# A change to a kernel

A Trainium2 kernel in raw Bass. Each change is traced through the code before it is run; then its result is given, and at the end why.

## The inputs

From the reference program:

~~~python
D_MODEL = 1024
BATCH = 1
SEQ = 256
DEPTH = 2
N_MIXERS = 3
GRID_W = 64
Q_BLOCK = 128
EPS = 1e-6
D_FF = 2816
FFN_RES = 0.5
DIFF_HEAD_DIM = 64
DIFF_HEADS = D_MODEL // (2 * DIFF_HEAD_DIM)
ROPE_THETA = 500000.0
ROPE_DIMS = DIFF_HEAD_DIM // 4
NA_HEAD_DIM = 64
NA_HEADS = D_MODEL // NA_HEAD_DIM
NA_WIN_H = 8
NA_WIN_W = 16
GQA_HEAD_DIM = 64
GQA_Q_HEADS = D_MODEL // GQA_HEAD_DIM
GQA_KV_HEADS = GQA_Q_HEADS // 4
AXIAL_THETA = 10000.0
N_A = len(range(0, DEPTH, N_MIXERS))
N_B = len(range(1, DEPTH, N_MIXERS))
N_C = len(range(2, DEPTH, N_MIXERS))
DEPTH_2 = 1
HEAD_DIM = 64
N_MOBA_HEADS = 8
N_FOX_HEADS = 8
MOBA_WIDTH = N_MOBA_HEADS * HEAD_DIM
FOX_WIDTH = N_FOX_HEADS * HEAD_DIM
MOBA_BLOCK = 256
MOBA_TOPK = 3
Q_CHUNK = 128
ROPE_DIM = HEAD_DIM // 4
D_FF_2 = 11 * D_MODEL // 4
CONV_WIDTH = 3
NORM_EPS = 1e-6
N_BRANCH = 2
NEG_INF = -1e30
IN_SPLITS = (MOBA_WIDTH, MOBA_WIDTH, MOBA_WIDTH, FOX_WIDTH, FOX_WIDTH, FOX_WIDTH, N_FOX_HEADS, N_BRANCH * D_MODEL)
def setup_inputs(seed=0):
    out = dict(first_inputs(seed))
    for name, value in second_inputs(seed + 1).items():
        if name != "x":
            out[name + "_2"] = value
    return out
def setup_inputs(seed=0):
    import zlib
    import numpy as np
    out = dict(_drawn_inputs(seed))
    spreads = {}
    factors = {'attn_norm_g_2': 8.0,
     'b_forget_2': 8.0,
     'b_gate_2': 5.538,
     'moba_q_norm_g_2': 8.0,
     'moba_k_norm_g_2': 8.0,
     'fox_q_norm_g_2': 8.0,
     'fox_k_norm_g_2': 8.0,
     'ffn_norm_g_2': 6.829,
     'ffn_conv_b_2': 8.0}
    for name, (base, spread) in spreads.items():
        noise = np.random.default_rng([zlib.crc32(name.encode()), seed]).standard_normal(out[name].shape)
        drawn = base * np.exp(spread * noise) if base else spread * noise
        out[name] = __import__('jax').numpy.asarray(drawn.astype(out[name].dtype))
    for name, factor in factors.items():
        out[name] = (out[name] * factor).astype(out[name].dtype)
    return out
~~~

## The kernel

This version passes the check below. Parts that the changes do not touch are left out, as marked.

~~~python
from contextlib import ExitStack
import concourse.bass as bass
from concourse import mybir
F32 = mybir.dt.float32
F32R = mybir.dt.float32r
ALU = mybir.AluOpType
ACT = mybir.ActivationFunctionType
AX_X = mybir.AxisListType.X
P = 128
S = 256
NT = S // P
D = 1024
KT = D // P
F = 2816
FC = 256
NCH = F // FC
FT = F // P
RING = 6
DMA2 = 32
UP = KT // 2
EPS = 1e-6
LAM_INIT = 0.8 - 0.6 * 1.0
HD = 64
GW = 64
GR = S // GW
NAH = 16
MASKED = -1e30
TAPS = 3
NAP = 16
SPLIT = (0, 1, 3, 4, 5, 7, 8, 11)
XB = [sum(8 if q in SPLIT or q == 6 else 4 for q in range(r)) for r in range(12)]
TB = [4 * r - (4 if r > 6 else 0) for r in range(13)]
SB = [0] + [4 * r - 4 - (4 if r > 6 else 0) for r in range(1, 13)]
NW = (0, 32, 96, 128)
C_ID, C_ROPE, C_CAUS, C_TRI, C_HEAD, C_END = 0, 128, 192, 320, 832, 840
C_WIN, C_ALL = C_END, C_END + 512
B_ATTN, B_FFN, B_SUB, B_CONV, B_END = 0, 8, 16, 17, 17 + 4 * 22
def build(nc, x, norm_g, ffn1_wg, ffn1_wu, ffn1_wd, ffn2_wg, ffn2_wu, ffn2_wd, diff_w_in, diff_w_out,
          diff_lambda, diff_subln, na_w_in, na_w_out, na_rpb, attn_norm_g_2, w_in_2, b_forget_2,
          b_gate_2, moba_q_norm_g_2, moba_k_norm_g_2, fox_q_norm_g_2, fox_k_norm_g_2,
          w_branch_moba_2, w_branch_fox_2, w_out_2, ffn_norm_g_2, w_ffn_up_2, ffn_conv_w_2,
          ffn_conv_b_2, w_ffn_down_2, const_pack, out):
    ctx = ExitStack()
    with ctx:
        def sb(name, shape, dt=F32):
            return ctx.enter_context(nc.sbuf_tensor(name, shape, dt))
        def sem(name):
            return ctx.enter_context(nc.semaphore(name))
        raw = sb("raw", [P, RING, 2, 512])
        whi = sb("whi", [P, RING, 2, 512], F32R)
        wlo = sb("wlo", [P, RING, 2, 512], F32R)
        h = sb("h", [P, NT, D])
        xhi = sb("xhi", [P, KT, S], F32R)
        xlo = sb("xlo", [P, KT, S], F32R)
        thi = sb("thi", [P, 2, S], F32R)
        tlo = sb("tlo", [P, 2, S], F32R)
        qkv = sb("qkv", [P, NT, 3 * D])
        qo = sb("qo", [P, 2 * KT * S])
        qT = qo[:, 0:KT * S].rearrange("p (k s) -> p k s", s=S)
        kT = sb("kT", [P, KT, S])
        osb = qo[:, KT * S:].rearrange("p (t c) -> p t c", t=NT)
        kT1 = qo[:, KT * S:].rearrange("p (k s) -> p k s", s=S)
        sqa = sb("sqa", [P, D])
        aux = sb("aux", [P, 8192])
        gpost = sb("gpost", [P, D])
        ex = sb("ex", [P, 3, 2, S])
        aT = sb("aT", [P, 2, 4, P])
        cst = sb("cst", [P, C_END])
        rowsA = sqa[0:96, 0:P]
        rowsB = sqa[0:B_END, P:2 * P]
        o_sb = qkv[:, :, 0:D]
        gA = sb("gA", [P, 96])
        gB = sb("gB", [P, B_END])
        qkg = sb("qkg", [P, 4, HD])
        lamv = sb("lamv", [P, 4, HD])
        lamp = sb("lamp", [P, 2, HD])
        lam = sb("lam", [P, 8])
        nh = sb("nh", [P, 32])
        ssx = sb("ssx", [P, NT])
        rx = sb("rx", [P, NT])
        ssy = sb("ssy", [P, NT, 2])
        ry = sb("ry", [P, NT])
        sso = sb("sso", [P, NT, 32])
        ro = sb("ro", [P, NT, 32])
        nmx = sb("nmx", [P, 2, 2])
        rs = sb("rs", [P, NT, 16])
        ri = sb("ri", [P, NT, 16])
        wf = sb("wf", [P, KT, 8])
        wfx = sb("wfx", [P, KT, 16], F32R)
        bfg = sb("bfg", [P, 8])
        lf = sb("lf", [P, 3, NT, 8])
        lf4 = aux[:, 6144:6144 + NT * P].rearrange("p (t c) -> p t c", t=NT)
        cB = aux[:, 6144 + S:6144 + 2 * S]
        cH = thi[:, 0]
        cL = thi[:, 1]
        cR = [(xhi, xlo)[hd // 4][:, UP + hd % 4] for hd in range(8)]
        wgt = sb("wgt", [P, 2])
        cw = sb("cw", [P, 4, 2])
        ident = cst[:, C_ID:C_ID + P]
        rope = cst[:, C_ROPE:C_ROPE + 64].rearrange("p (t c) -> p t c", t=NT)
        caus = cst[:, C_CAUS:C_CAUS + P]
# ... lines 102 to 107 stand in the diff
        cv2 = qkv[:, 1, 1024:1536].rearrange("p (f c) -> p f c", f=2)
        nab = aux[:, 0:4096].rearrange("p (a w k) -> p a w k", a=8, w=4)
        win = aux[:, 4096:4608].rearrange("p (w k) -> p w k", w=4)
        vwin = aux[:, 4096:8192].rearrange("p (w c) -> p w c", w=4)
        qB = qo[:].rearrange("p (a w k) -> p a w k", a=8, w=4)
        exw = ex[:].rearrange("p b c (q k) -> p (b c) q k", q=2)
        aTw = aT[:].rearrange("p b (d q) k -> p b d q k", d=2)[:, :, 0]
        gates = aux[:, 0:4096].rearrange("p (t c) -> p t c", t=NT)
        bgate = aux[:, 4096:6144]
        head_row = cst[:, C_HEAD:C_HEAD + 8]
        sq4 = [sqa[:]] + [qT[:, 4 * i:4 * i + 4, :].rearrange("p k c -> p (k c)") for i in range(2)] + [sqa[:]]
        thiB, tloB = xhi[:, KT - 2:KT], xlo[:, KT - 2:KT]
        junk = ex[:].rearrange("p a b c -> p (a b c)")[:, 0:D]
        pad = qT[0:64, 0:2, :].rearrange("p k c -> p (k c)")[:, 0:508].rearrange("p (j x) -> p j x", j=4)
        padx = qT[0:64, 2:4, :].rearrange("p k c -> p (k c)")[:, 0:508]
        ps = ctx.enter_context(nc.psum_tensor("ps", [P, 8, 512], F32))
        Y, Z = 0, 4
        scratch = nc.dram_tensor("rpb_scratch", (64, 508), F32, kind="Internal").ap()
        s_dma = [sem(f"unit_landed{i}") for i in range(RING)]
        s_hi = sem("hi_done")
        s_lo = sem("lo_done")
        s_used = sem("unit_used")
        s_cst = sem("ident_landed")
        s_cst2 = sem("consts_landed")
        s_rowsB = sem("rowsB_landed")
        s_yt = sem("y_bank_done")
        s_x = [sem(f"x_landed{i}") for i in range(3)]
        s_rows = sem("first_rows_landed")
        s_rowsA = sem("other_rows_landed")
        s_nh = sem("half_exponent_set")
        s_gT = sem("gains_transposed")
        s_gev = sem("gains_ready")
        s_gp = sem("post_gain_landed")
        s_src = sem("xt_source_ready")
        s_tr = sem("xt_transposed")
        s_xh = sem("xt_hi")
        s_xl = sem("xt_lo")
        s_ssx = sem("pre_norm_sum")
        s_rx = sem("pre_norm_rstd")
        s_si = sem("silu_done")
        s_hc = sem("hidden_ready")
        s_ht = sem("hidden_transposed")
        s_hth = sem("hidden_hi")
        s_htl = sem("hidden_lo")
        s_ssy = sem("post_norm_sum")
        s_ry = sem("post_norm_rstd")
        s_qa = sem("chunk_evac_act")
        s_qv = sem("chunk_evac_dve")
        s_qr = sem("qkv_ready")
        s_qt = sem("qk_transposed")
        s_qta = sem("qT_ready")
        s_ktv = sem("kT_ready")
        s_kta = sem("kT1_ready")
        s_kz = sem("kT_rest_zero")
        s_sc = sem("scores_done")
        s_mx = sem("max_done")
        s_ex = sem("exp_done")
        s_a = sem("probs_ready")
        s_at = sem("probs_transposed")
        s_ate = sem("probsT_ready")
        s_pv = sem("pv_done")
        s_sq = sem("head_squares")
        s_ss = sem("head_sums")
        s_ro = sem("head_rstd")
        s_v = sem("dve_step")
        s_p = sem("pool_step")
        s_pad = sem("pad_set")
        s_rp = sem("rpb_landed")
        s_scr = sem("scratch_written")
        s_win = sem("window_mask_landed")
        s_ilv = sem("rpb_interleaved")
        s_vw = [sem(f"window_values_landed{i}") for i in range(4)]
        s_qtd = sem("qT_second_head_ready")
        s_qte = sem("qT_first_head_ready")
        s_nab = sem("bias_landed")
        s_nar = sem("bias_ready")
        s_lam = sem("lambda_landed")
        s_lsum = sem("lambda_sums")
        s_lexp = sem("lambda_exp")
        s_b2 = sem("block2_small_landed")
# ... lines 188 to 212 left out
        def bank(b, t=0, w=2):
# ... lines 214 to 223 left out
        def hi(act, n0, it=0):
            if isinstance(it, int) and n0 + RING * it >= N_UNITS:
                return
            s = slot(n0)
            act.wait_ge(s_dma[s], DMA2 * (n0 // RING + 1) + DMA2 * it)
            act.wait_ge(s_used, n0 + 1 + RING * it)
            nc.scalar.copy(whi[:, s], raw[:, s]).then_inc(s_hi, 1)
        def lo(dve, n0, it=0):
            if isinstance(it, int) and n0 + RING * it >= N_UNITS:
                return
            s = slot(n0)
            dve.wait_ge(s_hi, n0 + 1 + RING * it)
            nc.vector.tensor_tensor(wlo[:, s], raw[:, s], whi[:, s].bitcast(F32), ALU.subtract).then_inc(s_lo, 1)
# ... lines 237 to 367 left out
        def last_rows(pe, n0, acts, base, ready=None):
# ... lines 369 to 454 left out
        def next_act(act, r, gain, q, last):
# ... lines 456 to 459 left out
            hi(act, last - 1 + RING)
            pre_act(act, q, 1)
            hi(act, last + RING)
        def post_act(act, q, yt, last, factor, r, gain, nq):
            for idx in range(4):
                t, i = idx // 2, idx % 2
                if idx == 2:
                    hi(act, last - 2 + RING)
# ... lines 468 to 486 left out
        def next_dve(dve, r, gain, last):
# ... lines 488 to 490 left out
            for j in range(2):
                lo(dve, last - 1 + j + RING)
        def post_dve(dve, steps, q, last, r, gain):
            dve.wait_ge(s_gp, 16 * (q + 1))
            for t in range(NT):
                cols = [slice(0, 512), slice(512, 1024)]
                for i in range(2):
                    dve.wait_ge(s_ssy, 4 * q + 2 * t + i + 1)
                    steps.done(nc.vector.tensor_tensor(osb[:, t, cols[i]], ps[:, Y + 2 * t + i], gpost[:, cols[i]], ALU.mult))
                dve.wait_ge(s_ry, 2 * q + t + 1)
                for i in range(2):
                    nc.vector.scalar_tensor_tensor(out=h[:, t, cols[i]], in0=osb[:, t, cols[i]], scalar=ry[:, t:t + 1],
                                                   in1=h[:, t, cols[i]], op0=ALU.mult, op1=ALU.add).then_inc(s_src, 1)
                if t == 0:
                    lo(dve, last - 2 + RING)
                    split_dve(dve, r, gain, 0, 0)
            next_dve(dve, r, gain, last)
        def chunks(eng, n0, body):
            with eng.Fori(0, NCH - 2) as it:
                body(it)
            body(NCH - 2)
        def gu_unit(sp, n0, it, j, c, wg, wu):
            def parts(dst):
                return [(dst[:, :, 0:FC], wg.rearrange("(k p) f -> p k f", p=P)[:, 2 * j:2 * j + 2, bass.ds(c * FC, FC)]),
                        (dst[:, :, FC:2 * FC], wu.rearrange("(k p) f -> p k f", p=P)[:, 2 * j:2 * j + 2, bass.ds(c * FC, FC)])]
            load(sp, n0, it, parts)
        def down_unit(sp, n0, it, w, row):
            def parts(dst):
                return [(dst[:, i], w[bass.ds(row, P), i * 512:(i + 1) * 512]) for i in range(2)]
            load(sp, n0, it, parts)
        def ffn_sp(sp, n0, wg, wu, wd, gain=None, after=None):
            for j in range(UP):
                gu_unit(sp, n0 + j, 0, j, 0, wg, wu)
                if after is not None:
                    after(j)
            with sp.Fori(0, NCH - 1) as it:
                for j in range(UP):
                    gu_unit(sp, n0 + 4 + j, it, j, it + 1, wg, wu)
                for j in range(2):
                    down_unit(sp, n0 + 8 + j, it, wd, it * FC + j * P)
            if gain is not None:
                post_gain(sp, gain)
            for j in range(2):
                down_unit(sp, n0 + 64 + j, 0, wd, (NCH - 1) * FC + j * P)
        def gate_up(pe, n0, it, units=range(UP)):
            for j in units:
                col_unit(pe, n0 + j, it, j, [Z, Z + 1])
        def ffn_pe_with(pe, f, n0, r, turn, early=False, nr=None, mid=None):
            b = 2 * NCH * f
            if mid is None:
                first_chunk(pe, n0, r)
            else:
                first_of_all(pe, n0, mid)
            gate_up(pe, n0 + 4, 0, range(2))
            turn(0)
            gate_up(pe, n0 + 4, 0, range(2, UP))
            def body(it, start):
                pe.wait_ge(s_htl, b + 2 * it + 2)
                row_unit(pe, n0 + 8, it, thi[:, 0], tlo[:, 0], Y, start, False)
                turn(it + 1)
                row_unit(pe, n0 + 9, it, thi[:, 1], tlo[:, 1], Y, False, False)
            body(0, True)
            if not early:
                with pe.Fori(1, NCH - 2) as it:
                    gate_up(pe, n0 + 4, it)
                    body(it, False)
                gate_up(pe, n0 + 4, NCH - 2)
                pe.wait_ge(s_htl, b + 2 * NCH - 2)
                row_unit(pe, n0 + 8, NCH - 2, thi[:, 0], tlo[:, 0], Y, False, False)
                turn(NCH - 1)
                held_rows(pe, [(n0 + 63, thi[:, 1], tlo[:, 1], None)] +
                          [(n0 + 64 + j, thiB[:, j], tloB[:, j], (s_htl, b + 2 * NCH - 1 + j)) for j in range(2)], Y, nr)
                return
            with pe.Fori(1, NCH - 1) as it:
                gate_up(pe, n0 + 4, it)
                body(it, False)
            if early:
                keep_warm(pe, 6, ps[:, Z, 0:P])
            pe.wait_ge(s_htl, b + 2 * NCH - 1)
            last_rows(pe, n0 + 64, [(thi[:, j], tlo[:, j]) for j in range(2)], Y, (s_htl, b + 2 * NCH))
        def rows_used(eng, n0, c, j):
            if isinstance(c, int) and c == 0:
                return
            eng.wait_ge(s_used, used(n0 + 8 + j) - RING + RING * c)
        def ffn_pe(pe, f, n0, r, nr, mid=None):
# ... lines 576 to 581 stand in the diff
                                                  hs[:, t, j * P:(j + 1) * P], ident)
                ins.then_inc(s_ht, 1)
            ffn_pe_with(pe, f, n0, r, hidden_t, nr=nr, mid=mid)
        def ffn_act(act, f, n0, r):
            b = NCH * f
            LAST = NCH - 1
            def swish(last, base=Z):
                act.wait_ge(s_used, used(last))
                for t in range(NT):
                    nc.scalar.activation(silu[:, t], ps[:, base + t, 0:FC], ACT.Silu, scale=rx[:, t:t + 1]).then_inc(s_si, 1)
            def hidden(c, j):
                if j == 0:
                    act.wait_ge(s_ht, b + c + 1)
                if isinstance(c, int) and c == LAST:
# ... lines 596 to 602 stand in the diff
            for j in range(1, UP):
                hi(act, n0 + RING + j)
            hidden(0, 0)
            hidden(0, 1)
            def body(it):
                for j in range(3):
# ... lines 609 to 618 stand in the diff
            def gated(c, base=Z):
                for t in range(NT):
                    dve.wait_ge(s_si, 2 * b + 2 * c + t + 1)
                    nc.vector.scalar_tensor_tensor(out=hs[:, t], in0=ps[:, base + t, FC:2 * FC], scalar=rx[:, t:t + 1],
                                                   in1=silu[:, t], op0=ALU.mult, op1=ALU.mult).then_inc(s_hc, 1)
            def hidden(c, j):
                dve.wait_ge(s_hth, 2 * b + 2 * c + j + 1)
                if isinstance(c, int) and c == NCH - 1:
# ... lines 627 to 649 stand in the diff
                for j in range(UP):
                    load(sp, n0 + UP * c + j, 0, lambda dst: [
                        (dst[:, i], w[(2 * j + i) * P:(2 * j + i + 1) * P, c0:c0 + 512]) for i in range(2)])
        def part_sp(sp, n0, w, cols=(0, 1)):
            for c, half in enumerate(cols):
                for j in range(2):
                    load(sp, n0 + 2 * c + j, 0, lambda dst: [
                        (dst[:, i], w[(2 * j + i) * P:(2 * j + i + 1) * P, half * 512:(half + 1) * 512]) for i in range(2)])
        def proj_sp(sp, n0, w, cols=(0, 1), late=None):
            part_sp(sp, n0, w, cols)
            for j in range(UP, KT):
                down_unit(sp, n0 + j, 0, w, j * P)
                if j == 6 and late is not None:
                    late()
        def chunk_bank(e, t, m=0):
            if m == 1 and e == 5:
                return Y + 2 * t
            return (Y if e == 0 else Z + 2 * (e % 2)) + t
        def chunk_pe(pe, m, n0, e, units):
            if e >= 2:
                pe.wait_ge(s_qa, 6 * m + e - 1)
                pe.wait_ge(s_qv, 6 * m + e - 1)
            for j in units:
                col_unit(pe, n0 + UP * e + j, 0, j, [chunk_bank(e, t, m) for t in range(NT)])
        def tops_act(act, n0, units=range(UP)):
            for j in units:
                hi(act, n0 + RING + j)
        def tops_dve(dve, n0, units=range(UP)):
            for j in units:
                lo(dve, n0 + RING + j)
        def evac_act(act, m, n0, e, r, order):
            act.wait_ge(s_used, used(n0 + UP * e + 3))
            if e == 0:
                act.wait_ge(s_rx, r + 1)
            nc.scalar.activation(qkv[:, 0, order[e] * 512:(order[e] + 1) * 512], ps[:, chunk_bank(e, 0, m)], ACT.Copy,
                                 scale=rx[:, 0:1]).then_inc(s_qa, 1)
        def evac_dve(dve, m, n0, e, r, order):
            dve.wait_ge(s_used, used(n0 + UP * e + 3))
            if e == 0:
                dve.wait_ge(s_rx, r + 1)
            nc.vector.tensor_scalar(qkv[:, 1, order[e] * 512:(order[e] + 1) * 512], ps[:, chunk_bank(e, 1, m)],
                                    rx[:, 1:2], None, ALU.mult).then_inc(s_qv, 1)
        def part_unit(pe, n0, r, u, half, banks, ii=(0, 1), stop=False):
            pe.wait_ge(s_lo, RING + n0 + u + 1)
            j, s = u % 2, slot(n0 + u)
            pe.wait_ge(s_xl, XB[r] + (2 * j + 2 if r == 6 else 2 * half + 2))
            for i in ii:
                k = UP * half + 2 * j + i
                last = mm3([ps[:, b] for b in banks], xhi[:, k], xlo[:, k], s, i, j == 0 and i == 0, stop and j == 1 and i == 1)
            if ii[-1] == 1:
                last.then_inc(s_used, 1)
        def part_quarter(pe, n0, r, u, at):
            pe.wait_ge(s_lo, RING + n0 + u + 1)
            j, s, i, t = u % 2, slot(n0 + u), at // 2, at % 2
            pe.wait_ge(s_xl, XB[r] + 2 * j + i + 1)
            k, c, o = 2 * j + i, slice(t * P, (t + 1) * P), ps[:, Y + 2 * t]
            nc.tensor.matmul(o, xhi[:, k, c], whi[:, s, i], start=k == 0, stop=False)
            nc.tensor.matmul(o, xhi[:, k, c], wlo[:, s, i], start=False, stop=False)
            last = nc.tensor.matmul(o, xlo[:, k, c], whi[:, s, i], start=False, stop=False)
            if at == 3:
                last.then_inc(s_used, 1)
        def end_rows(pe, n0, r, nr):
            pe.wait_ge(s_xl, XB[r] + (5 if r == 6 else 4))
            row_unit(pe, n0 + 4, 0, xhi[:, 4], xlo[:, 4], Y, False, False)
            held_rows(pe, [(n0 + j, xhi[:, j], xlo[:, j], (s_xl, XB[r] + j + 1) if r == 6 else None) for j in (5, 6, 7)], Y, nr)
        IN_ORDER = [0, 1, 2, 3, 4, 5]
        B2_ORDER = [0, 1, 3, 4, 2, 5]
        TASKS = [(p, t) for p in range(8) for t in range(NT)]
        NTASK = len(TASKS)
        NEX = 3
        NEXW = 6
        def qk_cols(kind, p):
            if kind == "b2":
                b = 0 if p < 4 else 3 * 512
                return b + (p % 4) * P, b + 512 + (p % 4) * P, b + 1024 + (p % 4) * P
            return p * P, D + p * P, 2 * D + p * P
        def keys(kind, t):
            return t + 1 if kind == "b2" else NT
        def qk_turn(pe, m, kind, which):
            for bk in range(4):
# ... lines 730 to 734 left out
                for p in (2 * bk, 2 * bk + 1):
                    c0 = qk_cols(kind, p)[which]
                    for t in range(NT):
                        o = ps[:, Y + bk, (p % 2) * S + t * P:(p % 2) * S + (t + 1) * P]
                        ins = nc.tensor.transpose(o, qkv[:, t, c0:c0 + P], ident)
# ... lines 740 to 745 left out
        def kT_act(act, m):
            for bk in range(4):
                act.wait_ge(s_qt, 8 * m + 4 + bk + 1)
                nc.scalar.copy(kT1[HD:P, 2 * bk:2 * bk + 2, :].rearrange("p k c -> p (k c)"),
# ... lines 750 to 757 left out
        def attn_pe(pe, m, kind, between):
# ... lines 759 to 797 left out
            def pv(i):
# ... lines 799 to 807 left out
                for c in range(n):
                    for st in range(keys(kind, t)):
                        ins = nc.tensor.matmul(ps[:, pv_bank(p // 4, t), (p % 4) * P + c * w:(p % 4) * P + (c + 1) * w],
                                               aT[:, i % 2, 2 * c + st], qkv[:, st, v0 + c * w:v0 + (c + 1) * w],
# ... lines 812 to 821 left out
        def attn_act(act, m, kind, between):
# ... lines 823 to 833 left out
            for i in range(NTASK + 2):
                between(i)
                if i >= 2:
# ... lines 837 to 844 left out
                    nc.scalar.copy(dst[:, 0:n, 0:k], src[:, 0:n, 0:k]).then_inc(s_ate, 1)
# ... lines 846 to 930 left out
        def by_query(hh, p):
            rows, cols = slice(hh * HD, (hh + 1) * HD), slice((p % 2) * S, (p % 2 + 1) * S)
            return (qB[rows, p, :, rows].rearrange("p b (g c) -> p b g c", g=GR),
                    ps[rows, Y + p // 2, cols].rearrange("p (g b c) -> p b g c", g=GR, b=4))
# ... lines 935 to 944 left out
        def by_column(rows, bk):
            return (kT[rows, 2 * bk:2 * bk + 2, :].rearrange("p a (c g) -> p a g c", g=GR),
                    ps[rows, Y + bk].rearrange("p (a g c) -> p a g c", a=2, g=GR))
        def na_k_act(act):
            for bk in range(4):
                act.wait_ge(s_qt, 8 + 4 + bk + 1)
                nc.scalar.copy(*by_column(slice(HD, P), bk)).then_inc(s_kta, 1)
# ... lines 952 to 955 left out
        def na_values(eng, half, tile):
# ... lines 957 to 959 left out
            for w in (2 * tile, 2 * tile + 1):
                for r in range(GR):
                    p0 = (r % 2) * GW + NW[w] // 4
                    eng.dma_start(vwin[r::GR, w, c], qkv[p0:p0 + 32, r // 2, 2 * D + c.start:2 * D + c.stop]).then_inc(s_vw[2 * half + tile], 16)
# ... lines 964 to 1010 left out
        def head_rows(hh, p):
            rows = slice(hh * HD, (hh + 1) * HD)
            return rows, ps[rows, Z + 2 + p % 2].rearrange("p (b h g c) -> p b h g c", b=4, h=2, g=GR)[:, :, hh]
        def token_rows(x, rows, p):
            return x[rows, p, :].rearrange("p (g b c) -> p b g c", g=GR, b=4)
        def na_out_act(act, n0, p):
# ... lines 1017 to 1019 left out
            for hh in range(2):
                rows, o = head_rows(hh, p)
                ins = nc.scalar.copy(token_rows(xhi, rows, p), o)
            ins.then_inc(s_xh, 1)
        def na_out_dve(dve, p):
            dve.wait_ge(s_xh, XB[6] + p + 1)
            for hh in range(2):
                rows, o = head_rows(hh, p)
                ins = nc.vector.tensor_tensor(token_rows(xlo, rows, p), o, token_rows(xhi, rows, p).bitcast(F32), ALU.subtract)
            ins.then_inc(s_xl, 1)
        def na_act(act, n0, between):
            b = NTASK
            for i in range(NTASK + 3):
                between(i)
                if i >= 3:
# ... lines 1035 to 1038 left out
                    nc.scalar.copy(aTw[:, j % 2], ps[:, Y + 1 + 2 * (j % 2), 0:2 * P].rearrange("p (q k) -> p q k", q=2)).then_inc(s_ate, 1)
# ... lines 1040 to 1075 left out
        def rope_dve(dve, steps, c0, groups):
            tmp = [qT[:, 0:4, :].rearrange("p k c -> p (k c)")[:, 0:groups * 16].rearrange("p (g c) -> p g c", c=16),
                   qT[:, 4:8, :].rearrange("p k c -> p (k c)")[:, 0:groups * 16].rearrange("p (g c) -> p g c", c=16)]
            for t in range(NT):
                v = qkv[:, t, c0:c0 + groups * HD].rearrange("p (g c) -> p g c", c=HD)
# ... lines 1081 to 1108 left out
        def conv_ffn_act(act):
# ... lines 1110 to 1123 left out
            def hidden(c, j):
                act.wait_ge(s_cc, 2 * c + j + 1)
                rows_used(act, n0, c, j)
                nc.scalar.copy(thi[:, j], cv2[:, j]).then_inc(s_hth, 1)
            act.wait_ge(s_rx, 8)
            for j in range(3):
                hi(act, n0 + RING + j)
            copy_up(n0 + 3, Y)
            hi(act, n0 + RING + 3)
            conv(0)
            hidden(0, 0)
            hidden(0, 1)
            def body(it):
                for j in range(3):
                    hi(act, n0 + RING + 4 + j, it)
                copy_up(n0 + 7 + RING * it)
                hi(act, n0 + RING + 7, it)
                conv(it + 1)
                for j in range(2):
                    hidden(it + 1, j)
                    hi(act, n0 + RING + 8 + j, it)
            chunks(act, n0, body)
        def conv_ffn_dve(dve, steps):
            b, n0 = NCH * 4, n["f4"]
# ... lines 1148 to 1164 left out
            def hidden(c, j):
                dve.wait_ge(s_hth, 2 * b + 2 * c + j + 1)
                nc.vector.tensor_tensor(tlo[:, j], cv2[:, j], thi[:, j].bitcast(F32), ALU.subtract).then_inc(s_htl, 1)
            for j in range(4):
                lo(dve, n0 + RING + j)
            conv(0)
            hidden(0, 0)
            hidden(0, 1)
            def body(it):
                for j in range(4):
                    lo(dve, n0 + RING + 4 + j, it)
                conv(it + 1)
                for j in range(2):
                    hidden(it + 1, j)
                    lo(dve, n0 + RING + 8 + j, it)
# ... lines 1180 to 1230 left out
        def _(pool):
# ... lines 1232 to 1252 left out
            for i in range(64):
                w, cc = i // 16, i % 16
                if i % 8 == 0:
                    pool.wait_ge(s_ht, i // 8 + 1)
# ... lines 1257 to 1304 left out
        def _(act):
            rows = norm_g.rearrange("i j (k c) -> (i j k) c", c=P)
            act.dma_start(rowsA[0:KT], rows[0:KT]).then_inc(s_rows, 16)
            act.dma_start(rowsA[KT:], rows[KT:]).then_inc(s_rowsA, 16)
            act.wait_ge(s_gT, 1)
            nc.scalar.copy(gA[:, 0:KT], ps[:, Y + 2, 0:KT]).then_inc(s_gev, 1)
            act.wait_ge(s_gev, 1)
            hi(act, 0)
            split_act(act, 0, gainA(0, 0), 0, 0)
            split_act(act, 0, gainA(0, 0), 0, 1)
            hi(act, 1)
            split_act(act, 0, gainA(0, 0), 1, 0)
            hi(act, 2)
            split_act(act, 0, gainA(0, 0), 1, 1)
            hi(act, 3)
            act.wait_ge(s_gT, 2)
            nc.scalar.copy(gA[:, KT:], ps[:, Y + 2, KT:96])
            nc.scalar.copy(gB[:], ps[:, Y + 2, P:P + B_END]).then_inc(s_gev, 1)
            for s in s_x:
                act.wait_ge(s, 16)
            hi(act, 4)
            for t in range(NT):
                pre_act(act, 0, t)
            hi(act, 5)
            ffn_act(act, 0, n["f0"], 0)
            post_act(act, 0, 1, n["f0"] + 65, 0.5, 1, gainA(0, 2), 1)
            def na_qkv_act(n0, r):
# ... lines 1332 to 1340 left out
                hi(act, n0 + UP * 5 + RING)
                def between(i):
                    if i == 8:
                        evac_act(act, 1, n0, 5, r, IN_ORDER)
                    if i in (2, 4, 7):
                        hi(act, n0 + UP * 5 + RING + (2, 4, 7).index(i) + 1)
                    if i in (14, 18):
                        hi(act, n["out1"] + RING + i // 18)
                return between
            def qkv_act(m, n0, r):
# ... lines 1351 to 1358 left out
                def between(i):
                    if i == 10:
                        evac_act(act, m, n0, 5, r, IN_ORDER)
                    if i in (2, 6, 10):
                        hi(act, n0 + UP * 5 + RING + 1 + i // 4)
# ... lines 1364 to 1370 left out
            for j in range(2):
                hi(act, n["out0"] + RING + j)
            out_act(act, 2, 1, Z, 1, gain_sub)
            for j in range(2, 5):
                hi(act, n["out0"] + RING + j)
# ... lines 1376 to 1381 left out
            for j in range(2, 5):
                hi(act, n["out1"] + RING + j)
# ... lines 1384 to 1388 left out
            nc.scalar.copy(wfx[:, :, 0:8], wf[:]).then_inc(s_wfh, 1)
# ... lines 1390 to 1394 left out
            for k in range(4):
                if k == 3:
                    act.wait_ge(s_ss, 5)
                nc.scalar.activation(sq4[k], qkv[:, k // 2, (k % 2) * 1536:(k % 2) * 1536 + D],
# ... lines 1399 to 1409 left out
            nc.scalar.copy(cH, ps[:, Y, 0:S]).then_inc(s_fh, 1)
# ... lines 1411 to 1417 left out
            def between_act(i):
                if i in (2, 3, 5):
                    hi(act, ng + 3 * UP + RING + (i + 1) // 2)
                if i == 14:
                    out_act(act, 9, 0, Y, 2)
                if i == 17:
                    hi(act, nb)
# ... lines 1425 to 1430 left out
            hi(act, nb + 1)
            out_act(act, 9, 1, Z, 1)
            hi(act, nb + 2)
            hi(act, nb + 3)
            sigmoid(1)
            hi(act, nb + 4)
            hi(act, nb + 5)
            out_act(act, 10, 0, Y, 2)
            hi(act, nb + 6)
            hi(act, nb + 7)
            hi(act, no)
            out_act(act, 10, 1, Z + 2, 1)
            for j in range(1, 6):
                hi(act, no + j)
# ... lines 1445 to 1448 left out
        def _(dve):
# ... lines 1450 to 1452 left out
            lo(dve, 0)
            split_dve(dve, 0, gainA(0, 0), 0, 0)
            lo(dve, 1)
            split_dve(dve, 0, gainA(0, 0), 0, 1)
            split_dve(dve, 0, gainA(0, 0), 1, 0)
            lo(dve, 2)
            split_dve(dve, 0, gainA(0, 0), 1, 1)
            lo(dve, 3)
            for i in range(4, RING):
                lo(dve, i)
# ... lines 1463 to 1466 left out
            def na_qkv_dve(n0, r):
# ... lines 1468 to 1476 left out
                lo(dve, n0 + UP * 5 + RING)
                def between(i):
                    if i == 8:
                        evac_dve(dve, 1, n0, 5, r, IN_ORDER)
                    if i in (3, 5, 8):
                        lo(dve, n0 + UP * 5 + RING + (3, 5, 8).index(i) + 1)
                    if i in (15, 17):
                        lo(dve, n["out1"] + RING + i // 17)
                return between
            def qkv_dve(m, n0, r, rotate):
# ... lines 1487 to 1498 left out
                def between(i):
                    if i == 10:
                        evac_dve(dve, m, n0, 5, r, IN_ORDER)
                    if i in (3, 7, 11):
                        lo(dve, n0 + UP * 5 + RING + (i + 1) // 4)
# ... lines 1504 to 1518 left out
            lo(dve, n["out0"] + RING)
            out_dve(dve, 2, 1, Z, 1, gain_sub)
            for j in range(1, 5):
                lo(dve, n["out0"] + RING + j)
# ... lines 1523 to 1532 left out
            for j in range(2, 5):
                lo(dve, n["out1"] + RING + j)
# ... lines 1535 to 1544 left out
            def head_scale(t):
                dve.wait_ge(s_ro, 4 + t + 1)
                for half in range(2):
                    v = qkv[:, t, half * 1536:half * 1536 + D].rearrange("p (g c) -> p g c", c=HD)
# ... lines 1549 to 1604 left out
            def between_dve(i):
                if i in (1, 3, 4, 9):
                    lo(dve, ng + 3 * UP + RING + (1, 3, 4, 9).index(i))
# ... lines 1608 to 1621 left out
            lo(dve, nb)
            out_dve(dve, 9, 1, Z, 1)
            lo(dve, nb + 1)
# ... lines 1625 to 1628 left out
            lo(dve, nb + 2)
            lo(dve, nb + 3)
            dve.wait_ge(s_sg, 2)
            merged(0)
            lo(dve, nb + 4)
            out_dve(dve, 10, 0, Y, 2)
            lo(dve, nb + 5)
            merged(1)
            lo(dve, nb + 6)
            out_dve(dve, 10, 1, Z + 2, 1)
            lo(dve, nb + 7)
            for j in range(5):
                lo(dve, n["out2"] + RING + j)
            def first_tile():
                lo(dve, n["out2"] + RING + 5)
# ... lines 1644 to 1840 left out
~~~

## The check

Each version is built for the chip and then run in the instruction-level simulator with its race detector on. The run must end, and the outputs must be finite and agree with the reference within bounds. A version can fail by a data race, a semaphore race, a deadlock, NaN or inf, wrong values, a read of memory that it has not written, or a refusal by the build. The simulator fills memory that was never written with NaN and refuses most reads of bytes that still belong to an earlier tile. The race detector takes semaphore waits and drains, with what follows from them, as order. Queue order serves between TensorE's matmuls and transposes, except in the row-tile case below; on another engine it does not order a compute instruction's write after an earlier compute instruction's read, whatever the distance. It also counts as data races, when nothing orders them, two engines on one PSUM bank and 32-partition quadrant, reads included; two matmuls from different row tiles of one tiling mode into one bank and quadrant; and two Pool instructions in which different Q7 cores both read or both write the same 16 partitions, the cores being counted from each operand's start partition. A wait on an engine's compute instruction covers its earlier compute instructions. Most reads of SBUF or PSUM bytes last written under another tensor's name are refused, padding included.

## Change 1, to the kernel above

~~~diff
--- before.py
+++ after.py
@@ -102,6 +102,7 @@
         tri = cst[:, C_TRI:C_TRI + 2 * S].rearrange("p (t c) -> p t c", t=NT)
         silu = qkv[:, 0, 0:512].rearrange("p (t c) -> p t c", t=NT)
         hs = qkv[:, 0, 512:1024].rearrange("p (t c) -> p t c", t=NT)
+        hT = qkv[:, 1, 0:512].rearrange("p (j s) -> p j s", j=2)
         ug = qkv[:, 0, 1024:2048].rearrange("p (t c) -> p t c", t=NT)
         cv0 = qkv[:, 1, 0:512].rearrange("p (f c) -> p f c", f=2)
         cv1 = qkv[:, 1, 512:1024].rearrange("p (f c) -> p f c", f=2)
@@ -576,6 +577,8 @@
             b = NCH * f
             def hidden_t(c):
                 pe.wait_ge(s_hc, 2 * b + 2 * c + 2)
+                if not isinstance(c, int) or c < NCH - 1:
+                    return
                 for j in range(2):
                     for t in range(NT):
                         ins = nc.tensor.transpose(ps[:, Z + 2 + j, t * P:(t + 1) * P],
@@ -596,7 +599,7 @@
                     nc.scalar.copy(thiB[:, j], ps[:, Z + 2 + j, 0:S]).then_inc(s_hth, 1)
                     return
                 rows_used(act, n0, c, j)
-                nc.scalar.copy(thi[:, j], ps[:, Z + 2 + j, 0:S]).then_inc(s_hth, 1)
+                nc.scalar.copy(thi[:, j], hT[:, j]).then_inc(s_hth, 1)
             hi(act, n0 + RING)
             act.wait_ge(s_rx, r + 1)
             swish(n0 + 3, Y)
@@ -609,10 +612,15 @@
                     hi(act, n0 + RING + 4 + j, it)
                 swish(n0 + 7 + RING * it)
                 hi(act, n0 + RING + 7, it)
-                for j in range(2):
-                    hidden(it + 1, j)
-                    if j == 0 or not isinstance(it, int):
+                if not isinstance(it, int):
+                    for j in range(2):
                         hi(act, n0 + RING + 8 + j, it)
+                    for j in range(2):
+                        hidden(it + 1, j)
+                    return
+                hidden(it + 1, 0)
+                hi(act, n0 + RING + 8, it)
+                hidden(it + 1, 1)
             chunks(act, n0, body)
         def ffn_dve(dve, f, n0):
             b = NCH * f
@@ -627,23 +635,42 @@
                     nc.vector.tensor_tensor(tloB[:, j], ps[:, Z + 2 + j, 0:S], thiB[:, j].bitcast(F32),
                                             ALU.subtract).then_inc(s_htl, 1)
                     return
-                nc.vector.tensor_tensor(tlo[:, j], ps[:, Z + 2 + j, 0:S], thi[:, j].bitcast(F32),
+                nc.vector.tensor_tensor(tlo[:, j], hT[:, j], thi[:, j].bitcast(F32),
                                         ALU.subtract).then_inc(s_htl, 1)
+            def turn_blocks(c, rows):
+                for i in rows:
+                    for q in range(4):
+                        ins = nc.vector.transpose(
+                            hT[32 * q:32 * q + 32].rearrange("p j (t c) -> p j t c", t=NT)[:, :, :, 32 * i:32 * i + 32],
+                            hs[32 * i:32 * i + 32].rearrange("p t (j c) -> p j t c", j=2)[:, :, :, 32 * q:32 * q + 32])
+                if rows[-1] == 3:
+                    ins.then_inc(s_ht, 1)
             lo(dve, n0 + RING)
             gated(0, Y)
-            for j in range(1, UP):
-                lo(dve, n0 + RING + j)
+            lo(dve, n0 + RING + 1)
+            dve.wait_ge(s_hc, 2 * b + 2)
+            turn_blocks(0, range(4))
             hidden(0, 0)
             hidden(0, 1)
+            lo(dve, n0 + RING + 2)
+            lo(dve, n0 + RING + 3)
             def body(it):
                 for j in range(3):
                     lo(dve, n0 + RING + 4 + j, it)
                 gated(it + 1)
                 lo(dve, n0 + RING + 7, it)
-                for j in range(2):
-                    hidden(it + 1, j)
-                    if j == 0 or not isinstance(it, int):
-                        lo(dve, n0 + RING + 8 + j, it)
+                if not isinstance(it, int):
+                    dve.wait_ge(s_hc, 2 * b + 2 * (it + 1) + 2)
+                    turn_blocks(it + 1, range(2))
+                    lo(dve, n0 + RING + 8, it)
+                    turn_blocks(it + 1, range(2, 4))
+                    lo(dve, n0 + RING + 9, it)
+                    for j in range(2):
+                        hidden(it + 1, j)
+                    return
+                hidden(it + 1, 0)
+                lo(dve, n0 + RING + 8, it)
+                hidden(it + 1, 1)
             chunks(dve, n0, body)
         def chunk_sp(sp, n0, w, cols):
             for c, c0 in enumerate(cols):
~~~

### Trace

1. The hunks.
 - New view `hT = qkv[:, 1, 0:512]`, shaped [128, 2, 256] fp32, over bytes that `cv0` and `o_sb` also name.
 - `hidden_t` on PE keeps its `s_hc` wait, but transposes and increments `s_ht` only for an integer c >= NCH-1.
 - ACT `hidden` copies `thi` from `hT` instead of banks Z+2, Z+3.
 - ACT `body` for dynamic trips runs `hi` of +8 and +9 before both `hidden`. The integer trip keeps its order.
 - DVE `hidden` subtracts from `hT`. New `turn_blocks` does 16 `nc.vector.transpose` and one `s_ht` increment.
 - DVE prologue and `body` get new waits on `s_hc`, and the `lo` calls move.

2. Trips. NCH = 11. `chunks` gives `Fori(0, 9)`, so it = 0..8, then `body(9)` as an integer. DVE turns chunk 0 in the prologue and chunks 1..9 in the loop; `body(9)` turns nothing. PE calls `turn(0)`, `turn(1)` (integers below 10, return), dynamic `turn(it+1)` for 2..9 (return), then `turn(NCH - 1)` = 10, which transposes. With `early`, `turn(10)` would sit in the dynamic loop, but `ffn_pe` passes no `early`. `s_ht` therefore gains 10 from DVE and 1 from PE per FFN, matching `b + c + 1`.

3. Is the index map right? Input `hs[32i+a, t, j*128+32q+b]` is taken in order p, j, t, c. Output is `hT[32q+b, j, t*128+32i+a]`, also in order j, t, c. Each 32-wide run is one 32×32 block, four per instruction, and i, q over 0..3 cover 128×128 for each j, t. The matmul wants feature on the partition and token t*128+row in the free dimension, as `ps[:, Z+2+j, t*P:...]` held. The result is the same tensor.

4. Is the operand legal? Both sides are SBUF, start at partitions 0/32/64/96, and have three free dims with an inner run of 32. The Trainium skill's VectorE page gives the transpose as 32×32 blocks going to SBUF; it does not say whether fp32 is accepted. There is one tensor input, so the different-quadrant hazard for two SBUF inputs does not arise. This leaves some residual doubt, with no printed line against it.

5. RAW on `hs`: `gated` writes it on DVE and the transposes read it on DVE. `dve.wait_ge(s_hc, 2 * b + 2 * (it + 1) + 2)` requires both increments of chunk it+1. For f = 0, it = 0 that is 4; chunks 0 and 1 give exactly 4. The prologue wait is 2. Both are satisfied by instructions issued earlier, so neither can block.

6. WAR on `hs`: does `gated(c+1)` overwrite while `turn_blocks(c)` reads? Queue order would not serve. Between them DVE `hidden(c, 0)` waits `s_hth`, incremented by an ACT copy that waited `s_ht >= b+c+1`. That increment is on the last transpose, i = 3, q = 3, which covers the fifteen earlier ones. `gated(10)` after `turn_blocks(9)` is ordered the same way.

7. WAR on `hT`: `turn_blocks(it+1, range(2))` writes before `lo(n0+RING+8, it)`, so the row unit's use is not yet known. Could it overtake the chunk-it subtraction? PE's gate units for chunk it+1 are issued before its `s_htl` wait for chunk it, so the `s_si` chain does not cover the reads. The DVE wait on `s_hc` does: it waits for `gated(it+1)`, a DVE compute instruction later than `hidden(it, 1)`, and a wait on an engine's compute instruction covers its earlier compute instructions. ACT's reads of `hT` are covered by the `s_hth` waits in `hidden(it, 0)` and `(it, 1)`.

8. RAW on `hT`: ACT waits `s_ht` at j = 0, covering all 16 transposes, and j = 1 follows it. DVE reads after `s_hth`, hence after `s_ht`.

9. Lost orders. Did the PE transposes protect anything else? `silu` rewrite by `swish(c+1)` on ACT needs `gated(c)` finished: ACT's `s_ht` wait now meets a DVE increment later than `gated(c)`. Banks Z, Z+1 are rewritten by chunk c+1's or c+2's gate units only after PE's `s_hc` wait, which stays ahead of the early return. Bank Y for chunk 0 is freed by `turn(0)`, whose wait also stays.

10. `thi` and `tlo` reuse: ACT still calls `rows_used`, and DVE writes `tlo` after `s_hth`, so PE's reads of the previous chunk are finished. PE still waits `s_htl` at 2*it+2.

11. Deadlock, first trip. Write N for n0. DVE order: lo N+6, gated 0, lo N+7, turn 0, hidden 0, lo N+8, lo N+9. PE needs lo N+4..N+7, then `s_htl` 2, then N+8. ACT does hi N+6, swish, hi N+7..N+9, then hidden; these hi need only N+1..N+3 used. No cycle.
 Trip 0: ACT does hi N+10..12, swish, hi N+13, hi N+14, hi N+15, hidden(1). hi N+14 needs row unit N+8, which needs `s_htl` 2 and lo N+8, both already issued on DVE. hi N+15 needs N+9, before which PE waits `s_hc` 4 from `gated(1)`; that precedes DVE's waits on those hi. DVE then does half the turns, lo N+14, the rest with `s_ht`, lo N+15, hidden(1). ACT's hidden waits on neither lo. Trips 1..8 shift by 6. Raw slots for N+14, N+15 free after lo N+8, N+9, issued earlier.

12. Trip 9: ACT and DVE both do hidden(10,0), unit +8, hidden(10,1), as before. PE transposes chunk 10 into Z+2, Z+3 after `s_hc` = 2b+22; the readers still use those banks under `c == LAST`.

13. Is `s_ht` with two incrementing engines a semaphore race? PE's increment 11 waits on `gated(10)`, a DVE instruction after every turn increment, so 1..10 precede it. For f = 1, DVE's increment 12 follows `s_hth` waits of chunk 10, whose ACT copy waited `s_ht` 11. Pool waits for 1..8 only. Each value has one possible incrementer. Pool's work behind its wait is partly left out, but the new increment still follows `gated(c)`, and through `s_si` the gate units.

14. Other users of `qkv[:, 1, 0:512]`: `o_sb` is read before the output projection; `gated(0)` follows `s_si`, then `used(n0+3)` on PE, which follows all that work. Later `evac_dve` writes there after a `s_used` wait beyond PE's final `s_htl` wait, covering the DVE and ACT reads. `hs` and `silu` lie in t = 0, so there is no overlap. Left-out lines might touch this span during an FFN; none printed does.

15. Weighing: the riskiest access is the early half of `turn_blocks(it+1)` over `hT`, closed by `dve.wait_ge(s_hc, ...)` on `gated(it+1)`. Residual doubts are the fp32 block transpose with a multi-dimensional pattern and unseen lines. The forecast is a pass.

Verdict before the run: it passes the check (chance of passing: 85 in 100).

### Result

The version passed the check. It also gave the right result on a Trainium2 chip.

## Why change 1 passed

A near version failed with a data race:

~~~text
PsumBankConflict: PSUM bank conflict (core 0): PE WRITE(ps) and the earlier Activation READ(ps) both use PSUM bank 4, partitions 0-31, and nothing orders them: the earlier instruction is Activation instruction #41 and engine PE is only synchronized with Activation instructions through #38.
Prior Instruction I-1343 : ACT Activation wait:S[unit_used]>=R[Activation_tmp_1340] out=[dt.float32@qkv_set:[[6144, 128], [1, 256]]] in=[dt.float32@ps_set+2048:[[4096, 128], [1, 256]], 0, dt.float32@rx_set:[[2, 128], [1, 1]], 0] func=ActivationFunctionType.Silu  update:S[silu_done]++1
[cut]
~~~

From that version to this one:

~~~diff
--- before.py
+++ after.py
@@ -577,7 +577,7 @@
             b = NCH * f
             def hidden_t(c):
+                pe.wait_ge(s_hc, 2 * b + 2 * c + 2)
                 if not isinstance(c, int) or c < NCH - 1:
                     return
-                pe.wait_ge(s_hc, 2 * b + 2 * c + 2)
                 for j in range(2):
                     for t in range(NT):
~~~

The easiest break is in PSUM. Gate units keep rewriting banks Z and Z+1 (Z = 4), but most chunks no longer have a PE transpose to make PE wait. What orders the rewrite is `pe.wait_ge(s_hc, 2 * b + 2 * c + 2)`, kept above the early return.

In the loop, `turn(it + 1)` waits for both `gated(it + 1)` increments before the next trip's `gate_up`. Each gated op waited on `s_si`, so ACT's Silu reads of those banks are done too. The other waits do not suffice. `s_htl` at `b + 2 * it + 2` covers only chunk `it`, and the `lo` of the next gate unit is issued on DVE before `gated(it + 1)`.

The near version returned before the wait. Its message names ACT's Silu reading `ps_set+2048` (2048 / 512 = bank 4) against a PE write, likely the next chunk's first gate matmul. The rule, two engines on one bank and quadrant unordered, is in the message and the PSUM page.

In SBUF, the first half of `turn_blocks(it+1)` rewrites `hT`. The DVE wait on `s_hc` puts it after `hidden(it, 1)`, and the `s_hth` waits put it after ACT's reads.

The trace in hindsight. The forecast was right. Step 9 decided it: the banks are rewritten "only after PE's `s_hc` wait, which stays ahead of the early return". Step 7 closed the `hT` reuse.

Step 11 is false in "ACT's hidden waits on neither lo": its `s_ht` wait needs the increment DVE issues after `lo` N+14, so it does depend on that one. There is still no cycle, since ACT issues hi N+14 before `hidden(1)`.

The pass, and the right result on the chip, settle step 4's doubt about this fp32 block transpose. Steps 13 and 14 rested partly on left-out lines.

To carry over. When a change moves a PE step to another engine, check whether the wait in front of that step also protected later matmuls into PSUM banks that ACT and DVE still read, and keep the wait even where its instructions go.
